# A change to a kernel

A Trainium2 kernel in raw Bass. Each change is traced through the code before it is run; then its result is given, and at the end why.

## The inputs

From the reference program:

~~~python
D_MODEL = 1024
BATCH = 1
SEQ = 512
DEPTH = 1
CHUNK = 64
HEAD_DIM = 64
N_HEADS_FOX = 8
N_HEADS_CHUNK = 8
WIDTH_FOX = N_HEADS_FOX * HEAD_DIM
WIDTH_CHUNK = N_HEADS_CHUNK * HEAD_DIM
LEFT_CHUNKS = 8
BAND_CHUNKS = LEFT_CHUNKS + 1
REL_CLIP = 128
Q_BLOCK = 128
D_FF = 2816
CONV_WIDTH = 3
LN_EPS = 1e-5
N_MOD = 6
PROJ_SIZES = (WIDTH_FOX, WIDTH_FOX, WIDTH_FOX, N_HEADS_FOX,
              WIDTH_CHUNK, WIDTH_CHUNK, WIDTH_CHUNK, D_MODEL, D_MODEL)
PROJ_COLS = sum(PROJ_SIZES)
DEPTH_2 = 2
N_MIXERS = 2
N_META = 16
N_HEADS = 16
QK_NOPE_DIM = 64
QK_ROPE_DIM = 32
QK_HEAD_DIM = QK_NOPE_DIM + QK_ROPE_DIM
V_HEAD_DIM = 64
Q_LORA_RANK = 384
KV_LORA_RANK = 256
ROPE_THETA = 10000.0
POOL_WINDOWS = (2, 4, 8, 16)
N_POOL_GROUPS = len(POOL_WINDOWS)
POOL_GROUP_DIM = D_MODEL // N_POOL_GROUPS
NORM_EPS = 1e-6
N_MLA_LAYERS = len(range(0, DEPTH_2, N_MIXERS))
N_POOL_LAYERS = DEPTH_2 - N_MLA_LAYERS
_drawn_inputs = setup_inputs
def setup_inputs(seed=0):
    out = dict(first_inputs(seed))
    for name, value in second_inputs(seed + 1).items():
        if name != "x":
            out[name + "_2"] = value
    return out
def setup_inputs(seed=0):
    import zlib
    import numpy as np
    out = dict(_drawn_inputs(seed))
    spreads = {}
    factors = {'rel_bias': 2.98, 'conv_b': 5.038, 'b_ada': 2.886, 'ffn_conv_b_2': 5.217}
    for name, (base, spread) in spreads.items():
        noise = np.random.default_rng([zlib.crc32(name.encode()), seed]).standard_normal(out[name].shape)
        drawn = base * np.exp(spread * noise) if base else spread * noise
        out[name] = __import__('jax').numpy.asarray(drawn.astype(out[name].dtype))
    for name, factor in factors.items():
        out[name] = (out[name] * factor).astype(out[name].dtype)
    return out
~~~

## The kernel

This version passes the check below. Parts that the changes do not touch are left out, as marked.

~~~python
from contextlib import ExitStack
import concourse.bass as bass
from concourse import mybir
P = 128
D = 1024
KD = D // P
S1 = 512
META = 16
S2 = S1 + META
H1 = 8
H2 = 16
FF = 2816
# ... lines 13 to 15 left out
NOPE, ROPE = 64, 32
# ... lines 17 to 21 left out
SHIFT = 16
# ... lines 23 to 28 left out
AX = mybir.AxisListType
ds = bass.ds
# ... lines 31 to 37 left out
BLK0, _n = {}, 0
for _name, _b, _t in STAGES:
    BLK0[_name] = _n
# ... lines 41 to 43 left out
BATCH = {
# ... lines 45 to 52 left out
NB = {name: b for name, b, _ in STAGES}
FULL0, FREE0, _f, _u = {}, {}, 0, [0, 0, 0, 0]
# ... lines 55 to 61 left out
def tiles_in(name, k, before=None):
    return sum(1 for n, _, p in BATCH[name][:before] for j in range(n) if (p + j) % 4 == k)
# ... lines 64 to 69 left out
def free_before(name, batch, i, g=0):
    k = (BATCH[name][batch][2] + i) % 4
    return g * tiles_in(name, k) + (FREE0[name][k] + tiles_in(name, k, batch) + i // 4)
TILES1 = [(i * QB, QB, (i + 1) * QB) for i in range(S1 // QB)]
TILES2 = TILES1[:3] + [(384, 72, 512), (456, 72, S2)]
# ... lines 75 to 82 stand in the diff
FOX1 = PAIRS1 // 2
HALF2 = 272
# ... lines 85 to 102 left out
def program(nc, xT, meta, stream, ada, vecs, consts, rel, rope, yT):
    with ExitStack() as ctx:
        def sb(name, cols, dt=F32):
            return ctx.enter_context(nc.sbuf_tensor(name, [P, cols], dt))
        def region(*tensors):
            with ExitStack() as over:
                return [over.enter_context(nc.sbuf_tensor(n, [P, c], dt)) for n, c, dt in tensors]
        def sem(name):
            return ctx.enter_context(nc.semaphore(name))
        X = sb("X", KD * S2)
        (PT_hi, PT_lo) = region(("PT_hi", 2 * 4 * 256, F32R), ("PT_lo", 2 * 4 * 256, F32R))
# ... lines 114 to 120 stand in the diff
        mod = sb("mod", 48)
        modp = sb("modp", 48)
# ... lines 123 to 129 left out
        small = sb("small", 12)
        (lnw_r,) = region(("lnw_r", 2 * 8 * KD + WIDE1, F32R))
        lnw = sb("lnw", 2 * 8 * KD + WIDE1)
# ... lines 133 to 140 stand in the diff
        (_, QK, XC, ada_w, ada_acc) = region(
            ("shift", SHIFT, F32), ("QK", 16 * S1, F32), ("XC", KD * S2, F32), ("ada_w", KD * D, F32),
            ("ada_acc", D, F32))
        (_, _, V_hi, V_lo, rel_raw, rel_hi, rel_lo, q_hi, q_lo, k_hi, k_lo, sel_bf, F_bf, F_tmp) = region(
            ("shift_", SHIFT, F32), ("over_QK", 16 * S1, F32), ("V_hi", 4 * D, F32R), ("V_lo", 4 * D, F32R),
            ("rel_raw", 2 * 256, F32), ("rel_hi", 2 * 2 * 256, F32R), ("rel_lo", 2 * 2 * 256, F32R),
            ("q_hi", S1, F32R), ("q_lo", S1, F32R), ("k_hi", 2 * S1, F32R), ("k_lo", 2 * S1, F32R),
            ("sel_bf", 8 * P, BF16), ("F_bf", S1, BF16), ("F_tmp", S1, BF16))
        (O_split, mg_hi, mg_lo, gate, acc) = region(
            ("O_split", SHIFT + 16 * S1, F32R), ("mg_hi", KD * S1, F32R), ("mg_lo", KD * S1, F32R),
            ("gate", 4 * S1, F32), ("acc", 4 * S1, F32))
        mid_hi, mid_lo = region(("mid_hi", KF * S2, F32R), ("mid_lo", KF * S2, F32R))
# ... lines 153 to 160 stand in the diff
        (_, up_w_hi, up_w_lo) = region(("over_wo", (H2 + KD) * S2, F32), ("up_w_hi", RING * BLK, F32R),
                                       ("up_w_lo", RING * BLK, F32R))
        z_all, band_w = region(("z_all", 5 * D, F32), ("band_w", 4 * P, F32))
        (_, bands) = region(("over_mid", 2 * KF * S2, F32), ("bands", 3 * BAND, F32))
        PS = ctx.enter_context(nc.psum_tensor("PS", [P, 4, 2 * 512], F32))
# ... lines 166 to 169 left out
        free = [sem(f"free{i}") for i in range(4)]
# ... lines 171 to 184 left out
        zero_ok = sem("zero_ok")
# ... lines 186 to 191 left out
        pt1_full, pt1_hi, pt1_lo, pv1_done = sem("pt1_full"), sem("pt1_hi"), sem("pt1_lo"), sem("pv1_done")
# ... lines 193 to 202 stand in the diff
        def halves(name):
# ... lines 204 to 217 left out
        def ht(t, k, n=S1):
            return t[:, k * S2:k * S2 + n]
# ... lines 220 to 309 left out
        def wtile(t, slot, kk, m, cols=4):
# ... lines 311 to 318 left out
        def wait_tile(eng, name, bi, i, g=0):
            n, end, _ = BATCH[name][bi]
            if i == n - 1:
                eng.wait_ge(w_used, g * NB[name] + (BLK0[name] + end + 1 + RING))
            else:
                per = sum(x[0] - 1 for x in BATCH[name])
                own = sum(x[0] - 1 for x in BATCH[name][:bi])
                eng.wait_ge(full, g * per + (FULL0[name] + own + i + 1))
        def wait_out(eng, name, bi, i, g=0):
# ... lines 328 to 338 left out
        def wait_half_out(eng, name, s, i):
            if s == 0:
                eng.wait_ge(mo_a, TAIL0[name] + i + 1)
            else:
                bi, g = (i // 4, 0) if name == "pool" else (0, 1)
                wait_out(eng, name, bi, i % 4, g)
        def out_sem(name, bi, i):
            return free[(BATCH[name][bi][2] + i) % 4]
        class Chain:
            def __init__(self, eng, s):
                self.eng, self.s, self.base, self.k, self.g, self.per = eng, s, 0, 0, None, 0
            def done(self, ins):
                ins.then_inc(self.s, 1)
                self.k += 1
            def wait(self, back=0):
                n = self.base + self.k - back
                self.eng.wait_ge(self.s, n if self.g is None else self.g * self.per + n)
            def turn(self, g, per):
                self.base, self.k, self.g, self.per = self.base + self.k, 0, g, per
# ... lines 358 to 377 stand in the diff
                return Q2[:, ds(p * (2 * S2) + par * S2, S2)]
            if name == "k":
                return K2[64 * par:64 * par + 64, ds(p * S2, S2)]
            return v_raw2[:, :].rearrange("p (t c) -> p t c", t=5)[:, :, ds(p * P + par * 64, 64)]
        def head_part(name, par, hi):
            if name in ("q", "k"):
# ... lines 384 to 391 stand in the diff
                    (x[:, :, 0, 96:P], x[:, :, 0, 64:96]), (x[:, :, 1, 0:32], x[:, :, 1, 32:64]))
        TURNED = (slice(64, P), slice(0, 64))
# ... lines 394 to 402 left out
        def rel_part1(t, p, par=None):
# ... lines 404 to 424 left out
        def _(sp):
# ... lines 426 to 479 left out
            for s in range(2):
                a, b = max(META, HALVES[s][0]), HALVES[s][1]
                for k in range(KD):
                    sp.wait_ge(xh_ok[s], TAIL_N["down_c"] * KD + k + 1)
                    sp.dma_start(yT[k][:, a - META:b - META], X[:, k * S2 + a:k * S2 + b]).then_inc(out_done, 16)
            sp.wait_ge(out_done, 2 * 16 * KD)
        @block.tensor
        def _(pe):
            cnt_ = {"sq": 0, "norm": 0}
            pe.sem_inc(w_used, RING)
            pe.sem_inc(pt_full, 2)
            pe.sem_inc(pv_done, 2)
            def spans(T, name=None):
                return [(0, S1, 0)] if T == S1 else [(*half(s, name), COL2) for s in range(2)]
            def mm3(out, w_h, w_l, x_h, x_l, cuts, start, stop):
                last = None
                for i, (w, x) in enumerate(((w_l, x_h), (w_h, x_l), (w_h, x_h))):
                    for a, b, c0 in cuts:
                        last = pe.matmul(out[:, c0 + a:c0 + b], w, x[:, a:b], start=start and i == 0,
                                         stop=stop and i == 2)
# ... lines 500 to 506 stand in the diff
                    kk = kks[bi_] if isinstance(kks, tuple) else kks
                    pe.wait_ge(w_lo_ok, n + (b + 1 + RING))
# ... lines 509 to 518 stand in the diff
                                       bi_ == len(blocks) - 1 and k == kk - 1)
                        if bi_ == len(blocks) - 1 and m < tiles - 1:
                            last.then_inc(full, 1)
                    last.then_inc(w_used, 1)
                    done += kk
                    if between is not None and bi_ == 0:
                        between()
# ... lines 526 to 547 left out
            def attention1():
                def scores(n):
# ... lines 550 to 559 left out
                    for j, (l, r) in enumerate(((q_lo, kh), (q_hi, kl), (q_hi, kh))):
                        for par in range(2):
                            rows = slice(64 * par, 64 * par + 64)
                            pe.matmul(scores1(n, par)[:, 0:w], l[rows, qs], r[rows, 0:w], start=j == 0, stop=False,
                                      skip_group_check=True)
# ... lines 565 to 577 left out
                    for par in range(2):
                        last = pe.matmul(scores1(n, par)[:, qs], ident_bf[:, :], mask[:, :], start=False, stop=True,
                                         skip_group_check=True)
                    last.then_inc(s1_full, 1)
                def turn_over(n, par):
                    pe.wait_ge(pn1_ok, 2 * n + par + 1)
                    if n:
                        pe.wait_ge(pt1_lo, 2 * n + par - 1)
                    pb = p_buf1(n, par)
                    for j in range(n % NQ1 + 1):
                        o = par * S1 + j * QB
                        last = pe.transpose(PS[:, 2, o:o + QB], pb[:, j * QB:(j + 1) * QB], ident[:, :])
                    last.then_inc(pt1_full, 1)
                def outputs(p, par, late):
                    pe.wait_ge(pt1_lo, 2 * (NQ1 * p + (3 if late else 1)) + par + 1)
                    if p and not late:
                        pe.wait_ge(o1_lo, 2 * p + par - 1)
                    n = 4 if late else 2
                    for j in range(n):
                        a = QB if j == n - 1 else 0
                        ps, vs = slice(par * 1024 + j * 256 + a, par * 1024 + (j + 1) * 256), slice(
                            j * D + p * P, j * D + (p + 1) * P)
                        o = par * S1 + 256 * late
                        for k, (l, x) in enumerate(((V_lo, PT_hi), (V_hi, PT_lo), (V_hi, PT_hi))):
                            last = pe.matmul(PS[:, 3, o + a:o + 256], l[:, vs], x[:, ps],
                                             start=not late and j == 0 and k == 0,
                                             stop=late and j == n - 1 and k == 2, skip_group_check=True)
                    last.then_inc(pv1_done, 1)
                scores(0)
                for n in range(STEPS1):
                    p, i = divmod(n, NQ1)
                    if n + 1 < STEPS1:
                        if n == 0:
                            pe.wait_ge(free[1], FREE0["merge"][1] + 1)
                        scores(n + 1)
                    if n == 0:
                        pe.wait_ge(free[2], FREE0["merge"][2] + 1)
                    for par in range(2):
                        turn_over(n, par)
                        if i == 2:
                            if n == 2:
                                pe.wait_ge(free[3], FREE0["merge"][3] + 1)
                            outputs(p, par, False)
                        elif i == 0 and p:
                            outputs(p - 1, par, True)
# ... lines 623 to 699 stand in the diff
                for m in range(KD):
# ... lines 701 to 703 left out
            def ada_turn(c):
                first = isinstance(c, int)
                if first:
# ... lines 707 to 710 left out
                    for i, k in enumerate(ADA_PE):
                        pe.wait_ge(ada_in[k], 16 * (c + 1))
                        ada_rows(ada_w[:, k * D:(k + 1) * D], cond[:, k:k + 1], i == 0, False).then_inc(ada_pe, 1)
# ... lines 714 to 728 left out
            with pe.Fori(0, 2) as g:
                for b in range(4):
                    slot = (BLK0["v"] + b) % RING
                    pe.wait_ge(w_lo_ok, g * 4 + (BLK0["v"] + b + 1 + RING))
                    for t in range(4):
                        if b == 0:
                            begin("v", 0, t, g)
                        for k in range(2):
                            kt = b * 2 + k
# ... lines 738 to 1102 left out
                        last.then_inc(full, 1)
                last.then_inc(w_used, 1)
# ... lines 1105 to 1111 stand in the diff
                with pe.Fori(1, 11) as g:
# ... lines 1113 to 1119 stand in the diff
            sum_x_squares("wo", 0, range(4, KD))
            head("up_b", "wo", 0, 0)
# ... lines 1122 to 1133 left out
        def _(gp):
            gp.sem_inc(w_lo_ok, RING)
# ... lines 1136 to 1158 left out
            def lower_heads1():
# ... lines 1160 to 1169 left out
                def lower_rel(p):
                    gp.wait_ge(rh_ok, p - FOX1 + 1)
                    gp.tensor_tensor(rel_part1(rel_lo, p), rel_raw[:, :], rel_part1(rel_hi, p).bitcast(F32),
                                     ALU.subtract).then_inc(rl_ok, 1)
# ... lines 1174 to 1184 left out
            def lower_doubled(n):
                slot = n % RING
                gp.wait_ge(w_hi_ok, n + 1)
                parts = zip(doubled(w_lo, n, slot), doubled(w_raw, n, slot), doubled(w_hi, n, slot))
                for i, ((lo, _), (_, raw), (hi, _)) in enumerate(parts):
# ... lines 1190 to 1205 stand in the diff
            lower_pieces("up_a")
# ... lines 1207 to 1212 left out
            gp.wait_ge(w_lo_ok, BLK0["wo"] + RING)
            for par, rows in enumerate(TURNED):
                gp.wait_ge(rope_hi, par + 1)
                gp.tensor_tensor(k2_lo[rows, par * S2:(par + 1) * S2], kr[rows, :],
                                 k2_hi[rows, par * S2:(par + 1) * S2].bitcast(F32), ALU.subtract)\
                  .then_inc(rope_lo, 1)
# ... lines 1219 to 1233 stand in the diff
                j = TAIL_N[name]
                for k in range(KD):
                    gp.wait_ge(wm_ok[s], j * KD + k + 1)
                    x = hf(X, k, s, name)
                    gp.tensor_tensor(x, x, hf(work, k % 2, s, name), ALU.add).then_inc(xh_ok[s], 1)
            lower_blocks(BLK0["wo"] + RING, BLK0["up_b"])
            for n in range(BLK0["up_b"], BLK0["up_b"] + RING):
                gp.wait_ge(w_hi_ok, n + 1)
# ... lines 1242 to 1246 left out
            gp.wait_ge(w_used, BLK0["pool"] + 2 + RING)
            gp.sem_inc(w_lo_ok, 2)
# ... lines 1249 to 1252 left out
        def _(act_):
# ... lines 1254 to 1258 left out
            def copy(out, in_, scale=1.0):
                return act_.activation(out, in_, ACT.Copy, scale=scale)
            def upper(name, b, g=0):
                n = BLK0[name] + b
                slot = n % RING
                per = NB[name]
# ... lines 1265 to 1383 left out
            def take_out(m):
                copy(hf(m_out, m, 1), pool_ps(m, 1), v1("pool_scale", m)).then_inc(free[m % 4], 1)
# ... lines 1386 to 1414 left out
            def attention1():
                def exps(n, par):
# ... lines 1417 to 1420 left out
                    act_.activation(p_buf1(n, par), scores1(n, par)[:, 0:keys_to1(n)], ACT.Exp,
                                    bias=small[:, c:c + 1], accum_out=small[:, 4 + c:5 + c]).then_inc(p1_ok, 1)
                def weights(n, par):
                    p, i = divmod(n, NQ1)
                    act_.wait_ge(pt1_full, 2 * n + par + 1)
                    if i == 0 and p:
                        act_.wait_ge(pv1_done, 4 * (p - 1) + 2 + par + 1)
                    elif i == 2:
                        act_.wait_ge(pv1_done, 4 * p + par + 1)
                    copy(pt_part1(PT_hi, n, par), pt_psum1(n, par)).then_inc(pt1_hi, 1)
                def take_out(p):
                    for par in range(2):
                        act_.wait_ge(pv1_done, 4 * p + 2 + par + 1)
                        copy(o_part1(p, par, 0), o_psum1(par)).then_inc(o1_hi, 1)
# ... lines 1435 to 1456 left out
                for par in range(2):
# ... lines 1458 to 1511 stand in the diff
                    act_.wait_ge(midl_ok, g * 2 + (mid0 + 1))
                    for m in range(4):
                        wait_tile(act_, up, 0, m, g)
                        c = layer * 8 * KF + 4 * m
                        act_.activation(ht(work, m, T)[:, a:], u(m)[:, a:], ACT.Identity,
                                        bias=v1("conv", g * 16 + (c + 3)), scale=v1("conv", g * 16 + (c + 2)))\
# ... lines 1518 to 1696 left out
            def take_uq(g, bi, j):
# ... lines 1698 to 1700 left out
                act_.activation(Q2[PLAIN[j], o:o + S2], PS[PLAIN[j], m, COL2:COL2 + S2], ACT.Copy,
                                scale=(NOPE + ROPE) ** -0.5).then_inc(q_ok, 1)
# ... lines 1703 to 1714 left out
            def take_uk(bi):
                for m in range(4):
                    wait_tile(act_, "uk", bi, m)
                    copy(ht(K2, 4 * bi + m, S2), psum2(m)).then_inc(out_sem("uk", bi, m), 1)
                if bi == 0:
                    for par, rows in enumerate(TURNED):
                        act_.wait_ge(kr_ok, 2 * par + 2)
                        copy(k2_hi[rows, par * S2:(par + 1) * S2], kr[rows, :]).then_inc(rope_hi, 1)
# ... lines 1723 to 1726 left out
            stage_head(0, 0, 1)
# ... lines 1728 to 1736 stand in the diff
                root(1, c + 1)
# ... lines 1738 to 1796 left out
        def _(v):
            cnt_ = {"r0": 0, "mean": 0, "hi": 0}
# ... lines 1799 to 1806 stand in the diff
            def loop(turns, per, body):
# ... lines 1808 to 1981 left out
            def attention1():
# ... lines 1983 to 1995 left out
                def normalize(n, par):
                    v.wait_ge(p1_ok, 2 * n + par + 1)
                    c = 2 * (n % 2) + par
                    r = small[:, 8 + c:9 + c]
                    chain.done(v.reciprocal(r, small[:, 4 + c:5 + c]))
                    chain.wait()
                    pb = p_buf1(n, par)
                    v.tensor_scalar(pb, pb, r, None, ALU.mult).then_inc(pn1_ok, 1)
                def weights(n, par):
                    v.wait_ge(pt1_hi, 2 * n + par + 1)
                    v.tensor_tensor(pt_part1(PT_lo, n, par), pt_psum1(n, par),
                                    pt_part1(PT_hi, n, par).bitcast(F32), ALU.subtract).then_inc(pt1_lo, 1)
                def take_out(p):
                    for par in range(2):
                        v.wait_ge(o1_hi, 2 * p + par + 1)
                        v.tensor_tensor(o_part1(p, par, 1), o_psum1(par), o_part1(p, par, 0).bitcast(F32),
                                        ALU.subtract).then_inc(o1_lo, 1)
# ... lines 2013 to 2025 left out
                for par in range(2):
# ... lines 2027 to 2084 stand in the diff
                for bi in (1, 3):
                    for m in range(4):
# ... lines 2087 to 2094 left out
                for m in range(4):
                    v.wait_ge(mh_ok, g * 4 + (m + 1))
                    o = (g * 4 + m) * S1
                    v.tensor_tensor(mg_lo[:, ds(o, S1)], acc[:, m * S1:(m + 1) * S1],
                                    mg_hi[:, ds(o, S1)].bitcast(F32), ALU.subtract).then_inc(ml_ok, 1)
# ... lines 2100 to 2420 left out
            def take_out(m):
                v.wait_ge(sqm_ok[0], TAIL0["pool"] + m + 1)
                v.tensor_scalar(hf(m_out, m, 0), pool_ps(m, 0), v1("pool_scale", m), None, ALU.mult).then_inc(mo_a, 1)
# ... lines 2424 to 2435 left out
            def take_uq(g, bi, j):
                m = BATCH["uq"][bi][2] + j
                o = (g * 8 + 2 * bi + j) * S2
                rows = TURNED[j]
# ... lines 2440 to 2448 left out
            def turn_kr(par):
# ... lines 2450 to 2456 left out
                v.tensor_tensor(kr[r, :], kr[r, :], w, ALU.add).then_inc(kr_ok, 1)
# ... lines 2458 to 2460 left out
                v.tensor_scalar(kr[twice, :], w, -1.0, None, ALU.mult).then_inc(kr_ok, 1)
# ... lines 2462 to 2472 left out
            for n in range(4, H2):
# ... lines 2474 to 2489 stand in the diff
            weigh_and_add("wo", 0, "mix_post", 0)
# ... lines 2491 to 2516 left out
def rows(a):
# ... lines 2518 to 2522 left out
    at = [0]
# ... lines 2524 to 2527 left out
    def cut(m, c0, width, kk=2):
# ... lines 2529 to 2544 left out
        both = np.stack([a, b], 2).reshape(D, 2 * FF)
# ... lines 2546 to 2563 left out
    for part in range(2):
# ... lines 2565 to 2597 left out
    for taps, bias in layers:
# ... lines 2599 to 2612 left out
    pos = np.arange(S2, dtype=np.float32)[None] / period[:, None]
    turn = np.zeros((2, P, S2), np.float32)
# ... lines 2615 to 2634 left out
~~~

## The check

Each version is built for the chip and then run in the instruction-level simulator with its race detector on. The run must end, and the outputs must be finite and agree with the reference within bounds. A version can fail by a data race, a semaphore race, a deadlock, NaN or inf, wrong values, a read of memory that it has not written, or a refusal by the build. The simulator fills memory that was never written with NaN and refuses most reads of bytes that still belong to an earlier tile.

## Change 1, to the kernel above

~~~diff
--- before.py
+++ after.py
@@ -75,8 +75,7 @@
 KEYS1 = [(i * QB, QB) for i in range(S1 // QB)]
 KEYS2 = KEYS1 + [(S1, META)]
 ATT = {"mla": (TILES2, KEYS2, S2, H2 // 2, 256)}
-STG = {"mla": ("q", "k", "v")}
-LEAD = 3
+ORDER2 = ((0, 1, 2, 3, 4), (0, 1, 2, 4, 3))
 PAIRS1 = 8
 NQ1 = S1 // QB
 STEPS1 = PAIRS1 * NQ1
@@ -114,7 +113,6 @@
         w_raw = sb("w_raw", RING * BLK)
         w_hi = sb("w_hi", RING * BLK, F32R)
         w_lo = sb("w_lo", RING * BLK, F32R)
-        (work_r,) = region(("work_r", 4 * S2, F32R))
         work = sb("work", 4 * S2)
         RS = sb("RS", S2)
         vec = sb("vec", NVEC)
@@ -133,8 +131,7 @@
         lnc = sb("lnc", 2 * 8 + 2 + 2 * KD)
         st = sb("st", 2 * 32)
         (m_out,) = region(("m_out", KD * S2, F32))
-        v_raw2, kr, v2_hi, v2_lo = region(("v_raw2", 5 * D, F32), ("kr", S2, F32), ("v2_hi", 2 * 5 * P, F32R),
-                                          ("v2_lo", 2 * 5 * P, F32R))
+        v_raw2, kr, v2 = region(("v_raw2", 5 * D, F32), ("kr", S2, F32), ("v2", 2 * 5 * P, F32))
         (_, sqx) = region(("over_H_hi", KD * S2, F32), ("sqx", KD * S2, F32))
         H_hi = sb("H_hi", KD * S2, F32R)
         H_lo = sb("H_lo", KD * S2, F32R)
@@ -153,8 +150,8 @@
         (Q2, K2, c_hi, c_lo, cos_t, sin_t) = region(
             ("Q2", H2 * S2, F32), ("K2", KD * S2, F32), ("c_hi", 5 * S2 + C_PAD, F32R),
             ("c_lo", 5 * S2 + C_PAD, F32R), ("cos_t", S2, F32), ("sin_t", S2, F32))
-        (_, _, PT2_hi, PT2_lo, _, q2_hi, q2_lo, k2_hi, k2_lo) = region(
-            ("over_Q2", H2 * S2, F32), ("over_K2", KD * S2, F32), ("PT2_hi", 4 * S2, F32R), ("PT2_lo", 4 * S2, F32R),
+        (_, _, PT2, _, q2_hi, q2_lo, k2_hi, k2_lo) = region(
+            ("over_Q2", H2 * S2, F32), ("over_K2", KD * S2, F32), ("PT2", 2 * 4 * S2, F32),
             ("over_c", 2560, F32), ("q2_hi", 2 * S2, F32R), ("q2_lo", 2 * S2, F32R),
             ("k2_hi", 2 * S2, F32R), ("k2_lo", 2 * S2, F32R))
         (OQ_lo, OK_hi) = region(("OQ_lo", H2 * S2 - SHIFT, F32R), ("OK_hi", SHIFT + KD * S2, F32R))
@@ -193,10 +190,10 @@
         o1_hi, o1_lo = sem("o1_hi"), sem("o1_lo")
         stg_hi, stg_lo = sem("stg_hi"), sem("stg_lo")
         s_full, nmax_ok = sem("s_full"), sem("nmax_ok")
-        p_ok, pn_ok = sem("p_ok"), sem("pn_ok")
-        pt_full, pt_hi, pt_lo = sem("pt_full"), sem("pt_hi"), sem("pt_lo")
+        p_ok = sem("p_ok")
+        pt_full, pt_ok = sem("pt_full"), sem("pt_ok")
         pv_done = sem("pv_done")
-        o_hi, o_lo = sem("o_hi"), sem("o_lo")
+        ln_ok, inv_ok, o_ok, o_hi, o_lo = sem("ln_ok"), sem("inv_ok"), sem("o_ok"), sem("o_hi"), sem("o_lo")
         a_ok, mh_ok, ml_ok = sem("a_ok"), sem("mh_ok"), sem("ml_ok")
         y_ok, s_ok, mid_ok, midh_ok, midl_ok = (sem(s) for s in ("y_ok", "s_ok", "mid_ok", "midh_ok", "midl_ok"))
         out_done = sem("out_done")
@@ -358,20 +355,13 @@
             def end(self, turns):
                 assert self.k == self.per, (self.k, self.per)
                 self.base, self.k, self.g = self.base + turns * self.per, 0, None
-        def over_pairs(eng, pairs, U, step, chain=None, per=0):
-            for t in range(LEAD):
+        def over_pairs(eng, pairs, U, step):
+            for t in range(U):
                 step(0, t, True, False)
-            with eng.Fori(0, pairs - 1) as p:
-                if chain is not None:
-                    chain.turn(p, per)
-                for t in range(LEAD, U + LEAD):
-                    if t < U:
-                        step(p, t, False, False)
-                    else:
-                        step(p + 1, t - U, False, False)
-            if chain is not None:
-                chain.end(pairs - 1)
-            for t in range(LEAD, U):
+            with eng.Fori(1, pairs - 1) as p:
+                for t in range(U):
+                    step(p, t, False, False)
+            for t in range(U):
                 step(pairs - 1, t, False, True)
         def head_raw(name, p, par):
             if name == "q":
@@ -384,8 +374,34 @@
                 t = {("q", 1): q2_hi, ("q", 0): q2_lo, ("k", 1): k2_hi, ("k", 0): k2_lo}[name, hi]
                 return t[0 if name == "q" else 64 * par:P if name == "q" else 64 * par + 64,
                          par * S2:(par + 1) * S2]
-            t = (v2_hi if hi else v2_lo)[:, par * 5 * P:(par + 1) * 5 * P].rearrange("p (t c) -> p t c", t=5)
-            return t[:, :, par * 64:par * 64 + 64]
+            return v2[:, par * 5 * P:(par + 1) * 5 * P].rearrange("p (t c) -> p t c", t=5)[:, :, par * 64:par * 64 + 64]
+        def v_weights2(par, j):
+            o = (par * 5 + j) * P
+            return v2[0:KEYS2[j][1], o:o + P]
+        def tile2(t):
+            i = ORDER2[t // 5][t % 5]
+            q0, qn, ke = TILES2[i]
+            return i, q0, qn, ke, 256 if i == 4 else 0
+        def scores2(t):
+            i, q0, qn, ke, c0 = tile2(t)
+            return PS[0:qn, t % 2, c0:c0 + ke]
+        def pt2(par, j, a, b):
+            if j < 4:
+                return PT2[:, (par * 4 + j) * S2 + a:(par * 4 + j) * S2 + b]
+            return lnw[0:META, par * 72 + a - 456:par * 72 + b - 456]
+        def o_psum2(par, late, sums=None):
+            a, b = ((0, 256), (256, S2))[late]
+            r = slice(0, P) if sums is None else slice(64 * (par ^ sums), 64 * (par ^ sums) + 64)
+            return PS[r, 1 if par and late else 3, 256 + a:256 + b]
+        def o_raw2(par, late=None):
+            a, b = (0, S2) if late is None else ((0, 256), (256, S2))[late]
+            return RS[64 * par:64 * par + 64, a:b]
+        def head2(p, par, back=0):
+            return p * 2 + (par + 1 - back)
+        def part2(p, par, late, back=0):
+            return p * 4 + (2 * (par - back) + late + 1)
+        def before2(p, par):
+            return (p, 0) if par else (p - 1, 1)
         def doubled(t, n, slot):
             x = t[:, slot * BLK:slot * BLK + 6 * P].rearrange("p (k j c) -> p k j c", k=3, j=2)
             return ((x[:, :, 0, 0:96], x[:, :, 0, 0:96]), (x[:, :, 1, 32:P], x[:, :, 1, 32:P]),
@@ -500,7 +516,7 @@
                 return last
             def begin(name, batch, i, g):
                 pe.wait_ge(free[(BATCH[name][batch][2] + i) % 4], free_before(name, batch, i, g) + 1)
-            def batch(name, bi, g, n, blocks, tiles, kks, cols, x, T, h_ready=None, between=None):
+            def batch(name, bi, g, n, blocks, tiles, kks, cols, x, T, h_ready=None, between=None, per=1, place=None):
                 done = 0
                 for bi_, b in enumerate(blocks):
                     slot = (BLK0[name] + b) % RING
@@ -509,10 +525,12 @@
                     for m in range(tiles):
                         if bi_ == 0:
                             begin(name, bi, m, g)
+                            if place is not None:
+                                place(m)
                         for k in range(kk):
                             kt = done + k
                             if m == 0 and h_ready is not None:
-                                pe.wait_ge(h_ready[0], h_ready[1] + kt + 1)
+                                pe.wait_ge(h_ready[0], h_ready[1] + per * (kt + 1))
                             xh, xl = x(kt)
                             last = mm3(PS[:, (BATCH[name][bi][2] + m) % 4, :], wtile(w_hi, slot, k, m, cols),
                                        wtile(w_lo, slot, k, m, cols), xh, xl, spans(T, name), bi_ == 0 and k == 0,
@@ -623,77 +641,68 @@
                 for par in range(2):
                     outputs(PAIRS1 - 1, par, True)
             def attention2():
-                tiles, keys, T, pairs, c0 = ATT["mla"]
-                nq = len(tiles)
-                U = 2 * nq
-                ns = len(STG["mla"])
+                pairs, U = H2 // 2, 10
                 def scores(p, t):
-                    par, i = divmod(t, nq)
-                    q0, qn, ke = tiles[i]
+                    par = t // 5
+                    i, q0, qn, ke, c0 = tile2(t)
                     if i == 0:
-                        pe.wait_ge(stg_lo, p * (2 * ns) + (par * ns + ns - 1))
+                        pe.wait_ge(stg_lo, p * 6 + (3 * par + 2))
                     pe.wait_ge(p_ok, p * U + (t + 1))
                     o = par * S2
-                    cuts = [(0, 256)] + ([(256, max(ke, 512))] if ke > 256 else [])
                     out = PS[:, t % 2, :]
-                    for a, b in cuts:
+                    for a, b in ([(0, ke)] if i < 4 else [(0, 256), (256, ke)]):
                         for j, (l, r) in enumerate(((q2_lo, k2_hi), (q2_hi, k2_lo), (q2_hi, k2_hi))):
                             pe.matmul(out[0:qn, c0 + a:c0 + b], l[:, o + q0:o + q0 + qn],
                                       r[:, o + a:o + b], start=j == 0, stop=False, skip_group_check=True)
                     pe.matmul(out[0:qn, c0 + q0:c0 + ke], ident_bf[:, 0:qn], causal_bf[:, 0:ke - q0],
                               start=False, stop=True, skip_group_check=True).then_inc(s_full, 1)
-                def turn_over(p, w):
-                    i = w % nq
-                    qn = tiles[i][1]
-                    pe.wait_ge(pn_ok, p * U + (w + 1))
-                    pe.wait_ge(pt_lo, p * U + (w + 1))
-                    pb = ht(work, w % 2, S2)
+                def turn_over(p, t):
+                    i, q0, qn, ke, c0 = tile2(t)
+                    pe.wait_ge(p_ok, p * U + (t + 3))
+                    pe.wait_ge(pt_ok, p * U + (t + 1))
+                    pb = ht(work, t % 2, S2)
                     for j in range(i + 1):
-                        k0, kn = keys[j]
-                        o = 512 * (w % 2) + j * qn
+                        k0, kn = KEYS2[j]
+                        o = 512 * (t % 2) + j * qn
                         last = pe.transpose(PS[0:kn, 2, o:o + qn], pb[0:qn, k0:k0 + kn], ident[0:qn, 0:qn])
                     last.then_inc(pt_full, 1)
-                def outputs(p, par, late, part=None):
-                    pe.wait_ge(pt_lo, p * U + (par * nq + (nq if late else 2) + 2))
-                    pe.wait_ge(stg_lo, p * (2 * ns) + (par + 1) * ns)
-                    if par == 0 and not late:
-                        pe.wait_ge(o_lo, p + 1)
-                    n = nq if late else 2
-                    for j in range(n) if part is None else (range(3, n) if part else range(3)):
-                        kn = keys[j][1]
-                        a, b = (256 if late else 0), (T if late else 256)
-                        if late:
-                            a = (256, 256, 256, 272, 456)[j]
-                        if j == nq - 1:
-                            sh, sl, so = work_r[:, 2 * S2:3 * S2], work_r[:, 3 * S2:4 * S2], 0
-                        else:
-                            sh, sl, so = PT2_hi, PT2_lo, j * S2
-                        vo = (par * nq + j) * P
-                        for n_, (l, r) in enumerate(((v2_lo, sh), (v2_hi, sl), (v2_hi, sh))):
-                            last = pe.matmul(
-                                PS[:, 3, 256 + a:256 + b], l[0:kn, vo:vo + P], r[0:kn, so + a:so + b],
-                                start=par == 0 and j == 0 and n_ == 0,
-                                stop=par == 1 and j == n - 1 and n_ == 2, skip_group_check=True)
-                    if part != 0:
+                def product(par, late, j, stop):
+                    a, b = (256 if late else 0), (S2 if late else 256)
+                    a0 = a
+                    a = max(a, TILES2[j][0])
+                    return pe.matmul(o_psum2(par, late)[:, a - a0:b - a0], v_weights2(par, j), pt2(par, j, a, b),
+                                     start=j == 0, stop=stop, skip_group_check=True)
+                def outputs_early(p, par):
+                    pe.wait_ge(pt_ok, p * U + (par * 5 + 2 + 2))
+                    pe.wait_ge(stg_lo, p * 6 + (3 * par + 3))
+                    pe.wait_ge(o_ok, part2(p, par, 0, 1) + 2)
+                    product(par, 0, 0, False)
+                    product(par, 0, 1, True).then_inc(pv_done, 1)
+                def outputs_late(p, par, pos, first=False):
+                    if pos == 0:
+                        pe.wait_ge(pt_ok, p * U + (par * 5 + 5 + 2))
+                        if not first:
+                            pe.wait_ge(o_ok, part2(p, par, 1, 2) + 2)
+                    for j in ((0, 4), (1,), (2,), (3,))[pos]:
+                        last = product(par, 1, j, pos == 3)
+                    if pos == 3:
                         last.then_inc(pv_done, 1)
                 def step(p, t, first, last):
+                    par, pos = divmod(t, 5)
                     if t + 2 < U:
                         scores(p, t + 2)
                     elif not last:
                         scores(p + 1, t + 2 - U)
+                    if pos == 4:
+                        outputs_early(p, par)
+                    elif not (first and par == 0):
+                        outputs_late(*before2(p, par), pos, first and par == 1)
                     turn_over(p, t)
-                    par, i = divmod(t, nq)
-                    if i == 3:
-                        outputs(p, par, False)
-                    elif i < 2 and par:
-                        outputs(p, 0, True, i)
-                    elif i < 2 and not first:
-                        outputs(p - 1, 1, True, i)
                 scores(0, 0)
                 scores(0, 1)
                 over_pairs(pe, pairs, U, step)
-                outputs(pairs - 1, 1, True, 0)
-                outputs(pairs - 1, 1, True, 1)
+                for pos in range(4):
+                    outputs_late(pairs - 1, 1, pos)
             pe.wait_ge(set_up, 1)
             norm(KD, S1, x_in, True, x1)
             def ada_rows(w, col, start, stop):
@@ -1105,7 +1114,6 @@
             for k in range(4):
                 pe.wait_ge(free[k], FREE0["wo"][k] + 1)
             attention2()
-            pe.wait_ge(o_lo, 8 + 1)
             def ox2(k):
                 return OK_hi[:, SHIFT + k * S2:SHIFT + (k + 1) * S2], ht(OQ_lo, 2 * k, S2)
             def ffn2(up, down, mid0):
@@ -1113,7 +1121,10 @@
                     batch(up, 0, g, g * 4 + BLK0[up], range(4), 4, 2, 4, hx(S2), S2)
                 batch(down, 0, 0, BLK0[down], range(12), 4, DOWN_ROWS, 4, mid(S2), S2, (midl_ok, mid0 + 1))
                 tail(down, mid(S2), DOWN_ROWS)
-            batch("wo", 0, 0, BLK0["wo"], range(4), 4, 2, 4, ox2, S2)
+            def wo_place(m):
+                if m in (1, 3):
+                    pe.wait_ge(o_ok, 2 + 2 * H2)
+            batch("wo", 0, 0, BLK0["wo"], range(4), 4, 2, 4, ox2, S2, (o_lo, 2), None, 2, wo_place)
             tail("wo", ox2, (2,) * 4)
             sum_x_squares("wo", 0, range(4))
             sum_squares("wo", 1)
@@ -1190,16 +1201,24 @@
                     ins = gp.tensor_tensor(lo, raw, hi.bitcast(F32), ALU.subtract)
                     if i == 3:
                         ins.then_inc(w_lo_ok, 1)
-            def split_head2(p, par, first=0, last=3):
-                ns = len(STG["mla"])
-                for j in range(first, last):
-                    n = par * ns + j
-                    gp.wait_ge(stg_hi, p * (2 * ns) + (n + 1))
-                    if not (isinstance(p, int) and p + n == 0):
-                        gp.wait_ge(stg_lo, p * (2 * ns) + n)
-                    name = STG["mla"][j]
+            def lower_qk2(p, par):
+                for j, name in enumerate(("q", "k")):
+                    gp.wait_ge(stg_hi, p * 4 + (2 * par + j + 1))
+                    if j:
+                        gp.wait_ge(stg_lo, p * 6 + (3 * par + 1))
                     gp.tensor_tensor(head_part(name, par, 0), head_raw(name, p, par),
                                      head_part(name, par, 1).bitcast(F32), ALU.subtract).then_inc(stg_lo, 1)
+                gp.wait_ge(stg_lo, p * 6 + (3 * par + 2))
+            def take_v2(p, par, first=False):
+                if not first:
+                    gp.wait_ge(pv_done, part2(p, par, 1, 2) + 2)
+                gp.tensor_copy(head_part("v", par, None), head_raw("v", p, par)).then_inc(stg_lo, 1)
+            def lower_o2(p, par):
+                gp.wait_ge(o_hi, head2(p, par))
+                rows = slice(64 * par, 64 * par + 64)
+                gp.tensor_tensor(OQ_lo[rows, ds(p * (2 * S2), S2)], o_raw2(par),
+                                 OK_hi[rows, ds(p * S2 + SHIFT, S2)].bitcast(F32), ALU.subtract).then_inc(o_lo, 1)
+                gp.wait_ge(o_lo, head2(p, par) + 2)
             lower_blocks(0, BLK0["merge"])
             lower_heads1()
             lower_blocks(BLK0["merge"] + RING, BLK0["up_a"])
@@ -1219,15 +1238,32 @@
                 gp.wait_ge(rope_lo, par + 1)
             lower_blocks(BLK0["wo"], BLK0["wo"] + 2)
             gp.wait_ge(w_lo_ok, BLK0["wo"] + 2 + RING)
-            split_head2(0, 0, 0, 2)
-            gp.wait_ge(stg_lo, 2)
+            lower_qk2(0, 0)
             lower_blocks(BLK0["wo"] + 2, BLK0["wo"] + 3)
-            split_head2(0, 0, 2, 3)
+            for k in range(4):
+                gp.wait_ge(free[k], FREE0["wo"][k] + 1)
+            gp.wait_ge(zero_ok, 1)
+            take_v2(0, 0, True)
             lower_blocks(BLK0["wo"] + 3, BLK0["wo"] + 4)
-            with gp.Fori(0, ATT["mla"][3] - 1) as p:
-                split_head2(p, 1)
-                split_head2(p + 1, 0)
-            split_head2(ATT["mla"][3] - 1, 1)
+            lower_qk2(0, 1)
+            take_v2(0, 1, True)
+            lower_qk2(1, 0)
+            take_v2(1, 0)
+            with gp.Fori(1, H2 // 2 - 1) as p:
+                lower_qk2(p, 1)
+                lower_o2(p - 1, 0)
+                take_v2(p, 1)
+                lower_qk2(p + 1, 0)
+                lower_o2(p - 1, 1)
+                take_v2(p + 1, 0)
+            p = H2 // 2 - 1
+            lower_qk2(p, 1)
+            lower_o2(p - 1, 0)
+            take_v2(p, 1)
+            gp.wait_ge(stg_lo, 3 * H2)
+            lower_o2(p - 1, 1)
+            for par in range(2):
+                lower_o2(p, par)
             def lower_one(name, b):
                 lower(BLK0[name] + b, (BLK0[name] + b) % RING)
             def add_x(name, s):
@@ -1458,54 +1494,45 @@
                     weights(STEPS1 - 1, par)
                 take_out(PAIRS1 - 1)
             def stage_head(p, par, j):
-                name = STG["mla"][j]
-                if name == "v" and not (isinstance(p, int) and p + par == 0):
-                    act_.wait_ge(pv_done, p * 4 + 2 * par)
+                name = ("q", "k")[j]
                 copy(head_part(name, par, 1), head_raw(name, p, par)).then_inc(stg_hi, 1)
             def attention2():
-                tiles, keys, T, pairs, c0 = ATT["mla"]
-                nq = len(tiles)
-                U = 2 * nq
-                ns = len(STG["mla"])
+                pairs, U = H2 // 2, 10
                 def exps(p, t):
-                    q0, qn, ke = tiles[t % nq]
+                    i, q0, qn, ke, c0 = tile2(t)
                     act_.wait_ge(nmax_ok, p * U + (t + 1))
                     act_.wait_ge(pt_full, p * U + (t + 1))
-                    act_.activation(ht(work, t % 2, S2)[0:qn, 0:ke], PS[0:qn, t % 2, c0:c0 + ke],
-                                    ACT.Exp, bias=small[0:qn, t % 2:t % 2 + 1],
-                                    accum_out=small[0:qn, 2 + t % 2:3 + t % 2]).then_inc(p_ok, 1)
-                def weights(p, w):
-                    par, i = divmod(w, nq)
-                    q0, qn, _ = tiles[i]
-                    act_.wait_ge(pt_full, p * U + (w + 3))
-                    if i in (0, 2):
-                        act_.wait_ge(pv_done, p * 4 + (2 * par + 1 + i // 2))
-                    nj = min(i + 1, 4)
-                    po = 512 * (w % 2)
-                    if i == 4:
-                        copy(work_r[0:META, 2 * S2 + q0:2 * S2 + q0 + qn], PS[0:META, 2, po + 4 * qn:po + 5 * qn])
-                    copy(PT2_hi[:, :].rearrange("p (j t) -> p j t", t=T)[:, 0:nj, q0:q0 + qn],
-                         PS[:, 2, po:po + nj * qn].rearrange("p (j t) -> p j t", t=qn)).then_inc(pt_hi, 1)
-                def take_out(p):
-                    act_.wait_ge(pv_done, p * 4 + 6)
-                    copy(OK_hi[:, ds(p * S2 + SHIFT, S2)], PS[:, 3, 256:256 + S2]).then_inc(o_hi, 1)
+                    act_.activation(ht(work, t % 2, S2)[0:qn, 0:ke], scores2(t), ACT.Exp,
+                                    bias=small[0:qn, t % 2:t % 2 + 1]).then_inc(p_ok, 1)
+                def turn_sums(p, par, late, first=False):
+                    if not first:
+                        act_.wait_ge(o_lo, head2(p, par, 2) + 2)
+                    act_.wait_ge(pv_done, part2(p, par, late) + 2)
+                    r = o_raw2(par, late)
+                    act_.activation(r, o_psum2(par, late, 1), ACT.Ln).then_inc(ln_ok, 1)
+                    act_.wait_ge(ln_ok, part2(p, par, late))
+                    act_.activation(r, r, ACT.Exp, scale=-1.0).then_inc(inv_ok, 1)
+                def round_o(p, par):
+                    act_.wait_ge(o_ok, part2(p, par, 1) + 2)
+                    copy(OK_hi[64 * par:64 * par + 64, ds(p * S2 + SHIFT, S2)], o_raw2(par)).then_inc(o_hi, 1)
                 def step(p, t, first, last):
-                    par, i = divmod(t, nq)
+                    par, pos = divmod(t, 5)
                     exps(p, t)
-                    if t:
-                        weights(p, t - 1)
-                    elif not first:
-                        weights(p - 1, U - 1)
-                    if i < ns:
+                    if pos < 2:
                         if par == 0:
-                            stage_head(p, 1, i)
+                            stage_head(p, 1, pos)
                         elif not last:
-                            stage_head(p + 1, 0, i)
-                    if t == 2 and not first:
-                        take_out(p - 1)
+                            stage_head(p + 1, 0, pos)
+                    if pos == 3 and not first:
+                        round_o(p - 1, par)
+                    if pos in (2, 4) and not (first and par == 0):
+                        turn_sums(*before2(p, par), pos // 4, first and par == 1)
                 over_pairs(act_, pairs, U, step)
-                weights(pairs - 1, U - 1)
-                take_out(pairs - 1)
+                p = pairs - 1
+                turn_sums(p, 1, 0)
+                round_o(p, 0)
+                turn_sums(p, 1, 1)
+                round_o(p, 1)
             def ffn(up, down, T, layer, mid0, behind_first=None, behind_up=None):
                 a = FIRST.get(down, 0)
                 def take(g, u):
@@ -1728,9 +1755,6 @@
             stage("uv")
             for k in range(4):
                 act_.wait_ge(free[k], FREE0["wo"][k] + 1)
-            act_.wait_ge(zero_ok, 2)
-            stage_head(0, 0, 2)
-            act_.wait_ge(zero_ok, 6)
             attention2()
             def before_up(name, s0, up):
                 c = 2 * TAIL_N[name]
@@ -1799,8 +1823,9 @@
             chain = Chain(v, dve)
             for k in range(4):
                 v.sem_inc(free[k], 1)
-            v.sem_inc(pt_lo, 2)
-            v.sem_inc(o_lo, 1)
+            v.sem_inc(pt_ok, 2)
+            v.sem_inc(o_ok, 2)
+            v.sem_inc(o_lo, 2)
             v.sem_inc(midl_ok, 1)
             v.sem_inc(a_ok, 4)
             v.sem_inc(ml_ok, 4)
@@ -2027,58 +2052,52 @@
                     weights(STEPS1 - 1, par)
                 take_out(PAIRS1 - 1)
             def attention2():
-                tiles, keys, T, pairs, c0 = ATT["mla"]
-                nq = len(tiles)
-                U = 2 * nq
+                pairs, U = H2 // 2, 10
                 def maximum(p, t):
-                    q0, qn, ke = tiles[t % nq]
+                    qn = tile2(t)[2]
                     v.wait_ge(s_full, p * U + (t + 1))
                     v.wait_ge(p_ok, p * U + (t + 1))
-                    v.tensor_reduce(small[0:qn, t % 2:t % 2 + 1], PS[0:qn, t % 2, c0:c0 + ke], AX.X,
-                                    ALU.max, negate=True).then_inc(nmax_ok, 1)
-                def normalize(p, w):
-                    _, qn, ke = tiles[w % nq]
-                    v.wait_ge(p_ok, p * U + (w + 3))
-                    r = small[0:qn, 4 + w % 2:5 + w % 2]
-                    chain.done(v.reciprocal(r, small[0:qn, 2 + w % 2:3 + w % 2]))
-                    chain.wait()
-                    pb = ht(work, w % 2, S2)[0:qn, 0:ke]
-                    v.tensor_scalar(pb, pb, r, None, ALU.mult).then_inc(pn_ok, 1)
-                def weights(p, w):
-                    i = w % nq
-                    q0, qn, _ = tiles[i]
-                    v.wait_ge(pt_hi, p * U + (w + 1))
+                    v.tensor_reduce(small[0:qn, t % 2:t % 2 + 1], scores2(t), AX.X, ALU.max, negate=True)\
+                        .then_inc(nmax_ok, 1)
+                def weights(p, t, first=False):
+                    par, pos = divmod(t, 5)
+                    i, q0, qn, ke, c0 = tile2(t)
+                    v.wait_ge(pt_full, p * U + (t + 3))
+                    if pos in (0, 2) and not first:
+                        v.wait_ge(pv_done, part2(p, par, pos // 2, 2) + 2)
                     nj = min(i + 1, 4)
-                    po = 512 * (w % 2)
+                    o = 512 * (t % 2)
                     if i == 4:
-                        o = slice(q0, q0 + qn)
-                        v.tensor_tensor(ht(work_r, 3, S2)[0:META, o], PS[0:META, 2, po + 4 * qn:po + 5 * qn],
-                                        ht(work_r, 2, S2)[0:META, o].bitcast(F32), ALU.subtract)
-                    a, b = (x[:, :].rearrange("p (j t) -> p j t", t=T)[:, 0:nj, q0:q0 + qn] for x in (PT2_hi, PT2_lo))
-                    v.tensor_tensor(b, PS[:, 2, po:po + nj * qn].rearrange("p (j t) -> p j t", t=qn),
-                                    a.bitcast(F32), ALU.subtract).then_inc(pt_lo, 1)
-                def take_out(p):
-                    v.wait_ge(o_hi, p + 1)
-                    v.tensor_tensor(OQ_lo[:, ds(p * (2 * S2), S2)], PS[:, 3, 256:256 + S2],
-                                    OK_hi[:, ds(p * S2 + SHIFT, S2)].bitcast(F32), ALU.subtract)\
-                        .then_inc(o_lo, 1)
+                        v.tensor_copy(pt2(par, 4, q0, S2), PS[0:META, 2, o + 4 * qn:o + 5 * qn])
+                    v.tensor_copy(PT2[:, par * 4 * S2:(par + 1) * 4 * S2]
+                                  .rearrange("p (j t) -> p j t", t=S2)[:, 0:nj, q0:q0 + qn],
+                                  PS[:, 2, o:o + nj * qn].rearrange("p (j t) -> p j t", t=qn)).then_inc(pt_ok, 1)
+                def take_out(p, par, late):
+                    v.wait_ge(inv_ok, part2(p, par, late))
+                    r = o_raw2(par, late)
+                    v.tensor_tensor(r, o_psum2(par, late, 0), r, ALU.mult).then_inc(o_ok, 1)
                 def step(p, t, first, last):
-                    normalize(p, t)
+                    par, pos = divmod(t, 5)
                     if t:
-                        weights(p, t - 1)
+                        weights(p, t - 1, first)
                     elif not first:
                         weights(p - 1, U - 1)
                     if t + 2 < U:
                         maximum(p, t + 2)
                     elif not last:
                         maximum(p + 1, t + 2 - U)
-                    if t == 2 and not first:
-                        take_out(p - 1)
+                    if pos == 1 and not first:
+                        take_out(p - 1, par, 1)
+                    if pos == 3 and not (first and par == 0):
+                        take_out(*before2(p, par), 0)
                 maximum(0, 0)
                 maximum(0, 1)
-                over_pairs(v, pairs, U, step, chain, U)
-                weights(pairs - 1, U - 1)
-                take_out(pairs - 1)
+                over_pairs(v, pairs, U, step)
+                p = pairs - 1
+                weights(p, U - 1)
+                take_out(p, 0, 1)
+                for late in range(2):
+                    take_out(p, 1, late)
             attention1()
             def take_merge(g):
                 v.wait_ge(ml_ok, g * 4 + 4)
@@ -2474,16 +2493,13 @@
                 take_uq(n // 8, n % 8 // 2, n % 2)
                 if n in (6, 9):
                     turn_kr(n // 9)
-                if n in (11, 13):
-                    v.memset((v2_hi if n == 11 else v2_lo)[:, :].bitcast(F32), 0.0).then_inc(zero_ok, 1)
+                if n == 11:
+                    v.memset(v2[:, :], 1.0).then_inc(zero_ok, 1)
             for bi in range(2):
                 for t in range(5):
                     wait_tile(v, "uv", bi, t)
                     o = t * D + bi * 512
                     v.tensor_copy(v_raw2[:, o:o + 512], PS[:, t % 4, 0:512]).then_inc(out_sem("uv", bi, t), 1)
-            for t in (PT2_hi, PT2_lo):
-                for a in (S2, 3 * S2 + 256):
-                    v.memset(t[:, a:a + P].bitcast(F32), 0.0).then_inc(zero_ok, 1)
             attention2()
             add_four(1)
             root(0, 1)
~~~

### Trace

1. Hunks in order.
- `STG`, `LEAD` go; `ORDER2` gives the q-tile order per head.
- `work_r` goes. `v2_hi`/`v2_lo` become one F32 `v2` (same 1280 columns). `PT2_hi`/`PT2_lo` become F32 `PT2` (same bytes).
- Semaphores `pn_ok`, `pt_hi`, `pt_lo` become `pt_ok`; `ln_ok`, `inv_ok`, `o_ok` are new.
- `over_pairs` loses its lead. New views: `pt2` (key tile 4 in `lnw`), `o_psum2` (PSUM pair 3 for par 0; late par 1 in pair 1), `o_raw2` in `RS`.
- PE: `batch` gets `per`, `place`; attention is rewritten with plain F32 products; `wo` waits `o_lo` per k.
- Pool: `lower_qk2`, `take_v2`, `lower_o2`. ACT: Ln/Exp sums, `round_o`. DVE: sem seeds, copies, multiply, `v2` memset 1.0.

2. Space. `v2` takes 2·5·128 F32, as the two old tensors together; `PT2` 8·S2, as before. Nothing grows.

3. Semaphore seeds. DVE increments `pt_ok` 2, `o_ok` 2, `o_lo` 2. PE still runs `pe.sem_inc(pt_full, 2)` and `pe.sem_inc(pv_done, 2)`, which match `pt_full >= p*U+t+1` for exps and `part2(...)+2`. Does `p_ok` have a seed? PE's `p_ok >= p*U+t+1` for scores t=0 and t=1 and turn_over's `t+3` both imply two seeds. The old code used the same offsets (`w + 3`), and its seed is among lines left out.

4. Formulas. `part2(p,par,late)` = 4p+2par+late+1, the count after that part. `part2(p,par,0,1)` = 4p+2(par−1)+1, one head back. PE produces pv in this order: early(0,0) at t=4, late(0,0) at t=5..8, early(0,1) at t=9, late(0,1) in the next pair. So the order is early, late per head, and `part2` counts it. On DVE `take_out` order: late at pos 1 of (p−1,par), early at pos 3 of `before2`. At t=8 of pair 0: before2(0,1)=(0,0) early, giving o_ok 3. Pair 1: t=1 takes (0,0) late, 4; t=3 takes (0,1) early, 5; t=6 takes (0,1) late, 6; t=8 takes (1,0) early, 7. Order matches.

5. ACT sums. pos 2 gives late=1 (2//4=0), so 0; pos 4 gives 1. At t=7 early(0,0): pv_done ≥ 1+2. At t=9 late(0,0): pv_done ≥ 4. Late(0,0) is finished by PE at t=8. Pair 1: t=2 early(0,1), t=4 late(0,1). ln and inv counts follow the order: `ln_ok >= part2` directly after its own increment, so Ln→Exp on `RS` is ordered.

6. Does this deadlock? At pair 0 DVE t=8 waits inv_ok ≥1, from ACT t=7, which needs pv_done 3 from PE t=4. PE early(0,0) at t=4 waits `pt_ok >= 4` (DVE weights 0 and 1), `stg_lo >= 3`, and `o_ok >= part2(0,0,0,1)+2` = −1+2=1. Met. PE late at t=5 waits `pt_ok >= 7`: five weights, the fifth being weights(4), run by DVE at t=5. It needs pt_full 7, from PE turn_over(4), which precedes. DVE at t=5 runs weights(4) before maximum(7), and needs nothing from PE t=5 first. `scores(7)` at PE t=5 needs `p_ok >= 8`: with two seeds, exps 0..5. exps(5) needs nmax 6 (DVE t=3) and pt_full 6 (transposes 0..3). Fine.

7. Early(0,1) at t=9: `o_ok >= part2(0,1,0,1)+2` = 1+2=3, so DVE take_out(0,0,early) at DVE t=8. That needs ACT t=7 after exps(7), which needs nmax 8 (DVE t=5) and pt_full 8 (transposes 0..5). DVE t=8 comes after weights(7), which needs pt_full 10, transposes through 7 (PE t=7), and maximum(1,0), which needs `s_full >= 11`, scores(1,0) at PE t=8. scores(1,0) needs `stg_lo >= 8`: 6+2. Pool order: qk(0,0), v(0,0), qk(0,1), v(0,1), qk(1,0): counts 2, 3, 5, 6, 8. stage_head(1,0,0) on ACT runs at t=5, j=1 at t=6, after exps(6). exps(6) needs only PE t=4. Closed.

8. `stage_head` guards: stg_hi count in pair p is 4p+2par+j+1: (0,0) two, then (p,1) at t=0,1, (p+1,0) at t=5,6. May ACT overwrite `q2_hi` of par 0 at t=5? Its readers are scores(0,0..4), the last at PE t=2. ACT at t=5 has passed exps(5), which waits nmax 6, hence s_full 6. Covered. The raw lower on Pool: `stage_head(1,0,0)` overwrites q2_hi par 0 that Pool read for q2_lo; scores waited stg_lo, so transitively ordered. Pool writing q2_lo waits stg_hi of the same head. Closed too.

9. Pair 1 head 0 V: `take_v2(1,0)` waits `part2(1,0,1,2)+2` = 4+2(−2)+1+1+2 = 4, i.e. late(0,0) done. Correct. `take_v2(p,1)`: 4p+2(−1)+2+2=4p+2, the late of (p−1,1), which is count 4(p−1)+4 plus 2. Correct.

10. Pool cycle. Loop p=1: qk(1,1) needs stg_hi 7,8 (ACT pair 1 t=0,1); lower_o2(0,0) needs o_hi 1 (ACT pair 1 t=3, needing o_ok 4, DVE pair 1 t=1); take_v2(1,1) needs pv_done 6, late(0,1) at PE pair 1 t=3. Then early(1,1) at t=9 wants stg_lo 12. scores(1,5) at PE t=3 wants stg_lo 11, and qk(1,1) precedes lower_o2. PE t=3 issues scores first; its `stg_lo` wait depends on ACT t=1. Then qk(2,0) from ACT t=5,6. lower_o2(0,1) needs o_hi 2 (ACT t=8). take_v2(2,0) last, needed by early(2,0). Consistent. `turn_sums(1,0,0)` at ACT t=7 waits `o_lo >= head2(1,0,2)+2` = 1+2: lower_o2(0,0). Present.

11. DVE pair 1 t=1 take_out(0,0,late) needs inv_ok 2, ACT t=9 of pair 0. Good. round_o(0,0) at ACT pair 1 t=3 needs o_ok 4. DVE t=1 also does maximum(3) needing scores(3) at PE t=1; p_ok ≥ 14 from exps(1,1). Good.

12. PSUM accumulation. `o_psum2` early and late of par 0 share pair 3: columns 256..511 (bank 6) for early, 512..783 (bank 7) for late. Different banks, so each `start=j==0` clears its own bank. Par 1: early `o_psum2` uses index 3 too, columns 256..511; late uses pair 1, columns 512..783, bank 3 of PSUM. scores2 uses pair t%2. With pair 1, c0=0, ke ≤512 uses bank 2 only; i=4 uses c0=256, ke=528, columns 256..783, both banks. When does i=4 fall on odd t? Par 0: pos 4, t=4, even. Par 1: ORDER2 puts 4 at pos 3, t=8, even. So pair 1's second bank is free of scores. i=3: ke=512, c0=0. Good; that explains ORDER2.

13. Late bank 3 start: product j=0, a=256, 272 columns over bank; j=4 in pos 0: a=456, o_psum2[200:272], start False, accumulates. j=2: TILES2[2][0]=256; j=3: 384. Stop at pos 3 only. j=4 has 16 rows in `lnw[0:META]`. Weights late for keys: does pt2 j=3 have columns 384..527? Tile 3 writes nj=4 columns 384..455, tile 4 writes 456..527. j=2: tile 2 writes 256..383. j=1 early: columns 128..255. Hence every read is written, and no zero memset is needed.

14. DVE rewriting `PT2` par at pair 1: weights(1,0) at pos 0 waits part2(1,0,0,2)+2 = 3, early(0,0) done; pos 2 waits late done. But tile 1 at pos 1 writes early columns only. Closed. Pos 3/4 par 1: tile 4 at pos 3 covered by pos 2's wait. weights(0, U−1) with first False in pair 0's tail: pos 4, no wait. weights(p, t−1, first) for par 1 in pair 0: skip.

15. PE early(0,0)→ o_psum reuse. late(p,par) pos 0 waits part2(p,par,1,2)+2, two heads back. Early(1,0) waits o_ok part2(1,0,0,1)+2 = 5: early(0,1). Good. Bank conflict: PE writes late par 0 bank 7 while ACT/DVE read bank 6: separate. ACT Ln reads bank 6 and DVE multiply reads it after inv_ok, which follows Exp after ln_ok. Ordered.

16. Partition alignment. `v2` holds par's V in columns par·64..+64, ones in the other half. So output rows 64·par are O, rows 64·(par^1) are sums: sums=1 selects par^1, sums=0 selects par. ACT reads PSUM partitions 64(par^1) and writes RS at 64·par: quadrant start 64/0 legal. DVE multiplies PSUM rows 64·par by RS rows 64·par: one PSUM input. Pool: `OK_hi` and RS same rows.

17. `RS` reuse. RS [P,S2] was used for norms earlier; first Ln write at pair 0 t=7 skips waits. Its earlier readers and writers are in lines left out; but pair 0 is behind nmax chains from DVE after its norm work. Likewise `lnw` rows 0..15, columns 0..143: `lnw` aliases `lnw_r`, holding layer norm weights, 2·8·KD+WIDE1 columns. Are those weights needed after attention for `mix_post` or the second layer? The name is used in omitted lines, as is whether the size exceeds 144: 128+WIDE1. With WIDE1 unseen, it probably holds weights for layer 1 normalisation and is a stage's scratch. Undecidable here.

18. `zero_ok`: DVE's memset of `v2` at n==11 increments once; Pool waits 1. Its old total was 6, all waits revised. The memset covers `v2` before Pool copies. Does v2 overlap H or `m_out`? It replaces v2_hi at identical offsets, and the memset time n=11 is the old one. Pool's first take_v2 waits free[k] ≥ FREE0["wo"]+1, so uv evacuations are done.

19. `PT2`'s first write on DVE versus Q2/K2: PT2 lies after over_Q2, over_K2, over the old place (c_hi region); the old memsets wrote there at the same point, and PE has finished uv by pt_full. `q2_lo` etc unchanged in place. `lower_qk2(0,1)` now precedes as before.

20. F32 plain matmul beside F32R: `PT2`, `v2`, both F32, legal. F32 is split by the hardware; accurate. `pt2` of `lnw` is F32. Unnormalised exps ≤1 and the row sum ≥1, so Ln is finite. Causal columns: within the diagonal tile masked exps become 0. `work` rows hold 0:ke; transposes read k0..k0+kn ≤ ke. For tile 3 ke 512, j ≤3. For tile 4, j=4 k0=512. Good. An unmasked stray: tile 4 q0=456, mask q0..ke of width 72 only; `causal_bf[:,0:72]`, so positions 512.. are included in order; j=3 tile 4 covers all 128 keys. Tile 3: mask width 128, rows 72. Good.

21. `wo`: `h_ready=(o_lo,2), per=2` waits 2+2(kt+1); o_lo ends at 2+16. `begin` precedes `place`; m=1 and 3 wait o_ok ≥ 34 before using pair 1 and 3, where late sums/O sit. m=0 writes pair 0, m=2 pair 2. Pair 0's last reader is exps (i even) at t=8; PE's last transpose waits `p_ok` through t+3=all. Pair 2's last reader is DVE weights(9): PE's final outputs_late waits pt_ok ≥ 7·10+12. Closed. o_ok counts 2 + 4·8 = 34 = 2+2·16. Equal.

22. Tail. ACT: turn_sums(7,1,0) waits o_lo ≥ head2(7,1,2)+2 = 16−2+2... head2 = 14+(1+1−2)=14, so 16; seed 2 plus heads through (6,1)=14 heads → 16. Pool gives lower_o2(6,1) after round_o(6,1) at ACT t=8 of pair 7. Met. DVE t=8 early(7,0) and then late(7,0) in the tail; round_o(7,0) needs o_ok 4·7+2+2=32. Present. `wait_ge(stg_lo, 48)`: 6·8=48. Equal.

23. `OQ_lo` over Q2 and `OK_hi` over K2: writing OK_hi rows 64·par at p·S2+SHIFT overwrites K2[p] shifted 16 columns, spilling into K2[p+1] columns 0..15 of those rows. When round_o(p,par) runs, ACT pair p+1 t=3/8: K2[p+1] par 0 rows were staged in pair p t=6, and its Pool lower read earlier? Rows 0..63 at par 0: head (p+1,0), staged and lowered (scores used). Rows 64..127, par 1: round_o at t=8 against (p+1,1) staged at t=1 and lowered before scores(5). ACT at t=8 passed nmax. Closed. `OQ_lo` starts at −0 with Q2 p·2·S2..+S2, the par 0 slot of Q2[p], all partitions read; head p is done. Closed.

24. Weighing. The waits and counts balance on first, middle and last trips, banks separate by ORDER2, and operands are legal. The riskiest access is `lnw` as scratch for key tile 4, and `RS`; their other users are not printed. For the PSUM side, `o_ok` in `outputs_early` closes the riskiest reuse. The forecast is a pass, with the residue on `lnw`.

Verdict before the run: it passes the check (chance of passing: 66 in 100).

### Result

The version passed the check.

## Why change 1 passed

A near version failed with a data race:

~~~text
RaceCondition: Serialization hazard (Pool instruction with Q7 core 4 reading SBUF partitions 64-79 then Pool instruction with Q7 core 0 reading SBUF partitions 64-79): the earlier instruction is Pool instruction #312 and engine Pool is only synchronized with Pool instructions through #311 when the current instruction issues; two Q7 cores both reading, or both writing, the same 16 SBUF partitions at the same time can corrupt data and hang the Pool engine (seen on trn2 hardware). Make the Pool engine wait for the earlier instruction's completion before it issues the current one.
Earlier instruction:
[cut]
~~~

From that version to this one:

~~~diff
--- before.py
+++ after.py
@@ -1261,4 +1261,5 @@
             lower_o2(p - 1, 0)
             take_v2(p, 1)
+            gp.wait_ge(stg_lo, 3 * H2)
             lower_o2(p - 1, 1)
             for par in range(2):
~~~

The easiest place to break is the last trip on Pool. `take_v2(p, 1)` copies through `v2[:, ...]`, which starts at partition 0, so core 4 serves partitions 64-79. `lower_o2(p - 1, 1)` works on `rows = slice(64 * par, 64 * par + 64)`, which starts at 64, so core 0 serves 64-79. Program order does not hold the second back; the Trainium skill's GPSIMD page says consecutive Pool instructions are no barrier between cores. The rule for two cores both reading the same 16 partitions comes from the message.

`gp.wait_ge(stg_lo, 3 * H2)` closes it: 16 heads of three increments make 48, and the last is `take_v2(7, 1)`. Inside the loop `lower_qk2(p + 1, 0)` stands between and ends by waiting for 6(p + 1) + 2, above the copy's 6p + 6. The last pair has no such call.

The near version lacks only that wait, and its message reports core 4 then core 0 reading 64-79. The pair is likely `take_v2(7, 1)` then `lower_o2(6, 1)`. The other neighbours hold: `lower_o2` waits on its own `o_lo`, and `lower_qk2` waits between its `q` and `k`.

The trace in hindsight. Step 22 touched the deciding line, `wait_ge(stg_lo, 48)`, but only checked its value. No step asked which Q7 cores serve `take_v2` and `lower_o2`, so the pass was forecast without closing its real risk.

Step 23 is false: "overwrites K2[p] shifted 16 columns, spilling into K2[p+1]". `OK_hi` begins at H2·S2 − SHIFT, and the write adds SHIFT + p·S2, giving H2·S2 + p·S2: exactly K2[p], no spill. Step 2 is false where it says `v2` takes as much "as the two old tensors together": `v2_hi` and `v2_lo` had 1280 columns each, 2560 together, and `v2` has 1280, so the space shrinks; that nothing grows still holds.

Steps 3 (`p_ok` seed), 17 (`lnw`, `RS`) and 21 (which pair each `wo` tile uses) rest on left-out lines. Step 20's "split by the hardware" is a guess. The simulator's pass settles the `lnw` and `RS` doubts for the check only.

To carry over. Recheck peeled last trips, where a call that supplied that wait in the loop is missing.
